# A change to a kernel

A Trainium2 kernel in raw Bass. Each change is traced through the code before it is run; then its result is given, and at the end why.

## The inputs

From the reference program:

~~~python
D_MODEL = 2048
BATCH = 1
SEQ = 256
DEPTH = 1
HEAD_DIM = 128
N_HEADS_DSA = 8
N_HEADS_MOBA = 8
KV_LATENT = 256
IDX_HEADS = 16
IDX_DIM = 64
DSA_TOPK_MAX = 256
MOBA_BLOCK = 256
MOBA_TOPK_MAX = 3
N_MEM = 256
N_HEADS_MEM = 4
D_FF = -(-8 * D_MODEL // (3 * 256)) * 256
ATTN_Q_BLOCK = 128
MOBA_Q_BLOCK = 64
DSA_WIDTH = N_HEADS_DSA * HEAD_DIM
MOBA_WIDTH = N_HEADS_MOBA * HEAD_DIM
MEM_WIDTH = N_HEADS_MEM * HEAD_DIM
SPLIT_SIZES = (DSA_WIDTH, KV_LATENT, IDX_HEADS * IDX_DIM, IDX_DIM, IDX_HEADS,
               MOBA_WIDTH, MOBA_WIDTH, MOBA_WIDTH, D_MODEL, D_MODEL)
IN_WIDTH = sum(SPLIT_SIZES)
ALPHA = (2.0 * DEPTH) ** 0.25
BETA = (8.0 * DEPTH) ** -0.25
LN_EPS = 1e-5
D_MIX = D_MODEL
D_FOURIER = D_MIX // 2
N_FOURIER_GROUPS = 4
FOURIER_GROUP = D_FOURIER // N_FOURIER_GROUPS
D_MLSTM = D_MIX - D_FOURIER
N_MLSTM_HEADS = 4
HEAD_V = D_MLSTM // N_MLSTM_HEADS
HEAD_QK = HEAD_V // 2
D_QK = N_MLSTM_HEADS * HEAD_QK
N_GATES = 4 * N_MLSTM_HEADS
CHUNK = 64
def setup_inputs(seed=0):
    out = dict(first_inputs(seed))
    for name, value in second_inputs(seed + 1).items():
        if name != "x":
            out[name + "_2"] = value
    return out
def setup_inputs(seed=0):
    import zlib
    import numpy as np
    out = dict(_drawn_inputs(seed))
    spreads = {}
    factors = {'b_gate': 8.0,
     'kv_norm_g': 8.0,
     'idx_k_norm_g': 8.0,
     'idx_k_norm_b': 8.0,
     'norm1_w_2': 8.0,
     'mlstm_norm_w_2': 28.144,
     'norm2_w_2': 8.0,
     'b_conv_2': 8.0,
     'norm_f_w_2': 7.681}
    for name, (base, spread) in spreads.items():
        noise = np.random.default_rng([zlib.crc32(name.encode()), seed]).standard_normal(out[name].shape)
        drawn = base * np.exp(spread * noise) if base else spread * noise
        out[name] = __import__('jax').numpy.asarray(drawn.astype(out[name].dtype))
    for name, factor in factors.items():
        out[name] = (out[name] * factor).astype(out[name].dtype)
    return out
~~~

## The kernel

This version passes the check below. Parts that the changes do not touch are left out, as marked.

~~~python
from contextlib import ExitStack
import numpy as np
import concourse.bass as bass
from concourse import mybir
F32 = mybir.dt.float32
F32R = mybir.dt.float32r
BF16 = mybir.dt.bfloat16
I32 = mybir.dt.int32
ALU = mybir.AluOpType
ACT = mybir.ActivationFunctionType
AX_X = mybir.AxisListType.X
P = 128
S = 256
T = S // P
D = 2048
KT = D // P
HD = 128
HEADS = 8
HEADS_MEM = 4
LATENT = 256
IDX_HEADS = 16
IDX_DIM = 64
TOPK = min(256, S // 4)
FF = 5632
FT = FF // P
FC = FF // 512
LH = 4
DV = 256
ADA = 6 * D // P
ALPHA = 2.0 ** 0.25
LN_EPS = 1e-5
# ... lines 32 to 40 stand in the diff
    first = S * kt + skew(n, kt)
    return x[:, first:first + S]
def blocks_of(x, n, b):
    first, step = 2 * b * S + skew(n, 2 * b), S + skew(n, 2 * b + 1) - skew(n, 2 * b)
    return x[:, first:first + 2 * step].rearrange("p (k t) -> p k t", k=2)[:, :, 0:S]
TILES = [("latent", 3), ("q_idx", 8), ("v_moba", 8), ("w_uk", 1), ("w_uv", 1),
         ("qk", 24), ("gate_a", 16), ("gates", 32), ("out1", 16), ("k_mem", 4), ("q_mem", 4), ("v_mem", 4), ("o_mem", 4), ("up1", 8 * FC), ("down1", FT),
         ("lstm_q", 4), ("lstm_gates", 1), ("lstm_k", 4), ("lstm_v", 8), ("lstm_o", 8), ("fourier", 8), ("out2", 16),
         ("up2", 8 * FC), ("down2", FT)]
CHUNKS = [("latent", 1), ("q_idx", 2), ("v_moba", 2), ("w_uk", 2), ("w_uv", 2),
          ("qk", 6), ("gate_a", 4), ("gates", 12), ("k_mem", 1), ("q_mem", 1), ("v_mem", 1), ("up1", 2 * FC), ("lstm_q", 1), ("lstm_gates", 1), ("lstm_k", 1),
          ("lstm_v", 2), ("lstm_o", 2), ("fourier", 2), ("up2", 2 * FC)]
WIDE = [("out1", 16), ("o_mem", 4), ("down1", FT), ("out2", 16), ("down2", FT)]
COLS = [("b_gate", 2 * KT), ("b_ada", ADA), ("norm1", KT), ("norm2", KT), ("norm_m", 8), ("w_conv", 3 * 2 * FT),
# ... lines 55 to 62 left out
CH, _ = starts(CHUNKS)
SRC, _ = starts(WIDE)
# ... lines 65 to 71 left out
        self.eng, self.sem, self.n, self.i, self.per = eng, sem, 0, None, 0
# ... lines 73 to 82 left out
def at(first, i=None, per=0):
    return first if i is None else i * per + first
def two_blocks(nc, x, xt, memt, stream, w_ada, cols, ln_cols, rows, ln_g, ln_b, norm_f, c_row, gate_bias, dft, out, max_store, gate_store):
    with ExitStack() as ctx:
        def sem(name):
            return ctx.enter_context(nc.semaphore(name))
        place = [16512]
        def sb(name, shape, dt=F32, offset=None):
            here = place[0] if offset is None else offset
            if offset is None:
                size = int(np.prod(shape[1:])) * (2 if dt == BF16 else 4)
                place[0] += -(-size // 32) * 32
            return nc.alloc_sbuf_tensor_at(name, shape, dt, offset=here)
        raw = [sb(f"raw{s}", [P, D]) for s in range(4)]
        whi = sb("whi", [P, 4, 1024], F32R)
# ... lines 98 to 107 stand in the diff
        scale_col = sb("scale_col", [P, KT])
        small = sb("small", [P, 128])
        at_pool = place[0] + SHIFT + (at_shi - place[0]) % 1024
        at_pool2 = at_pool + 49152
        shi = sb("shi", [P, 4, S], F32R, at_shi)
        slo = sb("slo", [P, 4, S], F32R, at_shi + 4096)
        gate_row = sb("gate_row", [P, D], F32, at_xhi + 8192)
        gamma_mem = sb("gamma_mem", [P, D], F32, at_xhi)
# ... lines 116 to 128 stand in the diff
        kw = sb("kw", [P, T, IDX_DIM + IDX_HEADS], F32, at_pool + 2048)
        kn = sb("kn", [P, T, 2 * IDX_DIM], F32, at_pool + 3072)
        kc = sb("kc", [P, T, IDX_DIM], F32, at_pool + 4096)
        ksq = sb("ksq", [P, T, IDX_DIM], F32, at_pool + 4608)
        qi = sb("qi", [P, 8, S], F32, at_res)
        idx_r = sb("idx_r", [P, 2, 512], F32, at_res + 8192)
        score = sb("score", [P, T, S], F32, at_res + 12288)
        best8 = sb("best8", [P, T, 8], F32, at_res + 14336)
        wi = sb("wi", [P, T, IDX_HEADS], F32, at_res + 14400)
        kiT = sb("kiT", [P, S], F32, at_res + 14592)
        qs = sb("qs", [P, 2, S], F32, at_res)
        vs = sb("vs", [P, 2, T, HD], F32, at_res + 2048)
        att_ab = sb("att_ab", [P, 2, 384], F32, at_res + 4096)
# ... lines 142 to 144 left out
        sig = sb("sig", [P, 2, 1024], F32, at_res)
        gated_a = sb("gated_a", [P, 1024], F32, at_res + 8192)
        gated_b = sb("gated_b", [P, 1024], F32, at_res + 12288)
        more_hi = {name: sb(f"more_hi_{name}", [P, 4, 1024], F32R, at - SHIFT) for name, at in
                   (("o_mem", at_pool), ("down1", at_pool2 + 16384), ("out2", at_pool2 + 1024), ("down2", at_pool2))}
        more_lo = sb("more_lo", [P, 4, 1024], F32R, at_pool + 16384 - SHIFT)
        place[0] = at_pool2
        kmT = sb("kmT", [P, HEADS_MEM, S])
        vm = sb("vm", [P, T, HEADS_MEM * HD])
        cb = sb("cb", [P, D])
        ada = [sb(f"ada{s}", [P, D]) for s in range(2)]
        gate_a = sb("gate_a", [P, KT, S], F32, place[0] - 2 * 4 * D)
        at_end = place[0]
# ... lines 158 to 164 stand in the diff
        gate_tiles = sb("gate_tiles", [KT, 2, P], F32, place[0])
        row = sb("row", [P, LATENT + 2 * IDX_DIM])
        mod = sb("mod", [P, ADA])
        expo = sb("expo", [P, 4])
# ... lines 169 to 176 stand in the diff
        hid = sb("hid", [P, FT, S], F32, at_pool - SHIFT)
        dhi = sb("dhi", [P, 4, S], F32R, at_pool + 45056 - SHIFT)
        dlo = [sb("dlo1", [P, 4, S], F32R, at_pool2 + 4096 - SHIFT), sb("dlo2", [P, 4, S], F32R, at_pool2 + 28672 + 1024 - SHIFT)]
        silu = sb("silu", [P, 1024], F32, at_pool2 - SHIFT)
        conv = sb("conv", [P, 2, 1024], F32, at_pool2 + 4096)
        gates_in_rows = [gate_row, sb("gate_row2", [P, D], F32, at_pool2 + 20480)]
        xn = sb("xn", [P, T, D], F32, at_pool)
        modulated = sb("modulated", [P, 2, 512], F32, at_pool + 16384)
        so = sb("so", [P, 8, S], F32, at_pool + 16384)
        lq = sb("lq", [P, LH, S], F32, at_pool + 24576)
        lk = sb("lk", [P, LH, S], F32, at_pool + 28672)
        mixT = sb("mixT", [P, KT, S], F32, at_pool + 32768)
        uf = sb("uf", [P, T, 1024], F32, at_pool2)
# ... lines 190 to 212 left out
        ps = ctx.enter_context(nc.psum_tensor("ps", [P, 8, 512], F32))
# ... lines 214 to 245 left out
        hi_ready = sem("hi_ready")
        lo_ready = sem("lo_ready")
        weights_used = sem("weights_used")
        pair_read = [sem(f"pair_read{p}") for p in range(2)]
        x_landed = sem("x_landed")
        xT_landed = [sem(f"xT_landed{q}") for q in range(4)]
        mem_landed = sem("mem_landed")
        mhi_ready = sem("mhi_ready")
        mlo_ready = sem("mlo_ready")
        consts_landed = sem("consts_landed")
        late_landed = sem("late_landed")
        cb_landed = sem("cb_landed")
        cb_ready = sem("cb_ready")
        ln_landed = sem("ln_landed")
# ... lines 260 to 266 stand in the diff
        shi_ready = sem("shi_ready")
        slo_ready = sem("slo_ready")
        var_ready = sem("var_ready")
        rstd_ready = sem("rstd_ready")
        mean_ready = sem("mean_ready")
        sq_ready = sem("sq_ready")
        ln_cols_landed = sem("ln_cols_landed")
        bank_done = sem("bank_done")
        added = sem("added")
        gated_ready = sem("gated_ready")
        shift_ready = sem("shift_ready")
        edge_sq = sem("edge_sq")
        edge_var = sem("edge_var")
        edge_root = sem("edge_root")
# ... lines 281 to 368 left out
        def _(sp):
# ... lines 370 to 381 left out
            for g in range(G // 4 * 4, G):
                sp.wait_ge(lo_ready, 2 * (g - 4) + 2)
                sp.dma_start(raw[g % 4][:], stream[g]).then_inc(raw_landed[g % 4], 16)
            def write(t, k):
                sp.dma_start(out[t * P:(t + 1) * P, cut(k)], xn[:, t, cut(k)]).then_inc(out_landed, 16)
            for k in range(4):
                sp.wait_ge(out_ready, k + 1)
                write(0, k)
            for k in range(2):
                sp.wait_ge(out_ready, 4 + k + 1)
                write(1, k)
                sp.wait_ge(act_out_ready, k + 1)
                write(1, 2 + k)
# ... lines 395 to 401 stand in the diff
            pool.memset(causal[:], 0.0).then_inc(built, 1)
            pool.wait_ge(built, 4)
            pool.affine_select(out=ident[:], in_=ident[:], compare_op=ALU.not_equal, fill=1.0, base=0,
                               pattern=[[-1, P]], channel_multiplier=1).then_inc(built, 1)
            for q0, c0, c1 in ((0, 0, 128), (128, 128, 384)):
                pool.affine_select(out=causal[:, c0:c1], in_=causal[:, c0:c1], compare_op=ALU.is_ge, fill=OUT_OF_SIGHT,
                                   base=q0, pattern=[[-1, c1 - c0]], channel_multiplier=1).then_inc(built, 1)
                pool.iota(iota_i[:, c0:c1], pattern=[[1, c1 - c0]], base=-q0, channel_multiplier=-1).then_inc(built, 1)
            pool.wait_ge(built, 9)
            pool.tensor_copy(dist[:], iota_i[:]).then_inc(built, 1)
            def power(n, w):
                pool.wait_ge(var_ready, n + 1)
                pool.tensor_tensor(rstd(n, 0, w), var(n, 0, w), expo[:, 0:w], ALU.pow).then_inc(rstd_ready, 1)
# ... lines 415 to 432 left out
            for t in range(T):
                for k in range(4):
                    ada_turns(first + 2 + 2 * (up_turns + 4 * t + k), 1, 2)
                    pool.tensor_tensor(res[:, t, cut(k)], res[:, t, cut(k)], gamma_mem[:, cut(k)], ALU.mult).then_inc(mem_scaled, 1)
                    pool.wait_ge(mem_scaled, 4 * t + k + 1)
                    pool.tensor_tensor(res[:, t, cut(k)], res[:, t, cut(k)], beta_mem[:, cut(k)], ALU.add).then_inc(mem_rows_ready, 1)
            ada_turns(first + 2 + 2 * (up_turns + 8), (ADA - first - 2) // 2 - up_turns - 8, 2)
            pool.wait_ge(ada_used, ADA)
            pool.wait_ge(weights_used, through(AT["lstm_q"] - 1))
# ... lines 442 to 471 left out
        def _(act):
# ... lines 473 to 491 left out
            def x_first_upper(b):
                if b % 2 == 0:
                    act.wait_ge(xT_landed[b // 2], 16)
                act.activation(blocks_of(xhi, 1, b), xT[:, 2 * b:2 * b + 2], ACT.Copy).then_inc(xhi_ready, 1)
            def x_upper(n, b0=0, b1=8, bank=0):
                for b in range(b0, b1):
                    act.wait_ge(xT_done, 8 * (n - 2) + b + 1)
                    act.activation(blocks_of(xhi, n, b), ps[:, bank + b].rearrange("p (k t) -> p k t", k=2), ACT.Copy)\
                       .then_inc(xhi_ready, 1)
            def x_upper_scaled(n, b, scale, shift):
# ... lines 502 to 512 left out
                act.activation(blocks_of(xhi, n, b), modulated[:, b % 2].rearrange("p (k t) -> p k t", k=2), ACT.Copy)\
                   .then_inc(xhi_ready, 1)
            def edge_square(e, t, k):
# ... lines 516 to 518 left out
                act.activation(ps[:, 4 * t + k], res[:, t, cut(k)], ACT.Square, bias=shift_of(t) if e < 2 else 0.0,
                               accum_out=square_sums(t, k, 1)).then_inc(edge_sq, 1)
# ... lines 521 to 523 left out
            def normed_squares(t):
                for k in range(4):
                    act.wait_ge(normed[t], k + 1)
                    act.activation(ps[:, 4 * t + k], res[:, t, cut(k)], ACT.Square, accum_out=square_sums(t, k, 1))\
                       .then_inc(edge_sq, 1)
            def centred_rows():
                act.wait_ge(offset_ready, 1)
                for k in range(4):
                    act.activation(res[:, 0, cut(k)], res[:, 0, cut(k)], ACT.Identity, bias=offset_of(0), scale=scale_of(0))\
                       .then_inc(chunk_ready[0], 1)
            def scaled_rows(count):
                act.wait_ge(scale_ready, count)
                for k in range(4):
                    act.activation(xn[:, 0, cut(k)], res[:, 0, cut(k)], ACT.Copy, scale=scale_of(0)).then_inc(chunk_ready[0], 1)
            def root(t, count):
                act.wait_ge(edge_var, count)
# ... lines 540 to 546 left out
            def first_chunk(n, g, scale, shift):
                x_upper_scaled(n, 0, scale, shift)
                x_upper_scaled(n, 1, scale, shift)
                upper(g, halves=(1,))
                upper(g + 1)
                for b in range(2, 8):
                    x_upper_scaled(n, b, scale, shift)
                    upper(g + (b + 2) // 2, halves=(b % 2,))
# ... lines 555 to 585 left out
            act.activation(ckhi[:].rearrange("p c t -> p (c t)"), ps[:, 4], ACT.Copy).then_inc(ckhi_ready, 1)
# ... lines 587 to 609 left out
            for n in range(2):
                read_out(CH["w_uk"] + n, g, tiles4(qk, 24 + 4 * n), half=n + 1)
# ... lines 612 to 615 left out
            g0 = AT["qk"]
            with act.Fori(0, 3) as i:
                for s in range(8):
                    upper(g0 + s + 1, i, 8)
                    if s % 4 == 3:
                        read_out(CH["qk"] + s // 4, g0 + s, qk[:, bass.ds(at(s - 3, i, 8), 4)].rearrange("p k t -> p (k t)"),
                                 i=i, per=8)
            g0, c0 = AT["gate_a"], CH["gate_a"]
            for head in range(HEADS):
                g, q = g0 + 2 * head, head % 4
                for j in range(2):
                    act.activation(qs[:, j], qk[:, 8 * j + head], ACT.Copy).then_inc(qv_ready, 1)
# ... lines 628 to 643 left out
            def gate(n, src, c, i):
# ... lines 645 to 647 left out
                for m in range(4):
                    ins = act.activation(sig[:, n, S * m:S * m + S], src(m), ACT.Sigmoid,
                                         bias=col[:, bass.ds(at(COL["b_gate"] + KT * n + u + m, i, 8), 1)])
# ... lines 651 to 668 left out
            def first_turn(src, hi=shi):
                for s in range(4):
                    act.activation(hi[:, s], src[:, s], ACT.Copy).then_inc(shi_ready, 1)
            def later_turns(name, src, n0, turns, hi=shi):
                g0 = AT[name] + 4 * n0
                def turn(i):
                    for s in range(4):
                        act.activation(hi[:, s], src[:, at(4 * n0 + s, i, 4)], ACT.Copy).then_inc(shi_ready, 1)
# ... lines 677 to 691 left out
            def last_turn(name, src, n0, hi=shi):
                for s in range(4):
                    act.activation(hi[:, s], src[:, 4 * n0 + s], ACT.Copy).then_inc(shi_ready, 1)
# ... lines 695 to 700 left out
            def squares(src, counts, centred, rows=(0, 1), dst=None):
                for t in rows:
                    act.wait_ge(mean_ready if centred else res_ready, counts[t])
                    bias = misc(2 + t) if centred else 0.0
                    act.activation(ps[:, 4 * t:4 * t + 4].rearrange("p b n -> p (b n)") if dst is None else dst[:], src[:, t],
# ... lines 706 to 714 left out
            def mem_upper(part):
                act.wait_ge(mem_landed, 16 * part + 16)
                for q in range(2):
                    k = 8 * part + 4 * q
                    act.activation(mhi[:, k:k + 4], mem_part[:, 4 * q:4 * q + 4], ACT.Copy).then_inc(mhi_ready, 1)
# ... lines 720 to 724 left out
            act.dma_start(res[:], x.rearrange("(t p) d -> p t d", p=P)).then_inc(x_landed, 16)
# ... lines 726 to 731 left out
            squares(res, (1, 2), True, (0,), gate_row)
            g0 = AT["k_mem"]
            upper(g0 + 1)
            squares(res, (1, 2), True, (1,))
# ... lines 736 to 771 left out
            g0, c0 = AT["up1"], CH["up1"]
# ... lines 773 to 778 left out
            first_chunk(3, g0, ln_col, ln_col[:, KT:2 * KT])
# ... lines 780 to 803 left out
            g0 = AT["lstm_q"]
# ... lines 805 to 816 left out
            first_chunk(4, g0, scale_col, mod)
            read_out(CH["lstm_q"], g0 + 3, tiles4(lq, 0))
# ... lines 819 to 888 left out
            g0, c0 = AT["up2"], CH["up2"]
# ... lines 890 to 895 left out
            first_chunk(5, g0, scale_col, mod[:, 3 * KT:4 * KT])
# ... lines 897 to 943 left out
            for k in range(2, 4):
                act.activation(xn[:, 1, cut(k)], xn[:, 1, cut(k)], ACT.Copy, scale=scale_of(1)).then_inc(act_out_ready, 1)
        @block.vector
        def _(dve):
# ... lines 948 to 956 left out
            def x_first_rest(b):
                dve.wait_ge(xhi_ready, b + 1)
                dve.tensor_tensor(blocks_of(xlo, 1, b), xT[:, 2 * b:2 * b + 2], blocks_of(xhi, 1, b).bitcast(F32), ALU.subtract)\
                   .then_inc(xlo_ready, 1)
            def x_rest(n, b0, b1, bank):
                for b in range(b0, b1):
                    dve.wait_ge(xhi_ready, 8 * (n - 1) + b + 1)
                    dve.tensor_tensor(blocks_of(xlo, n, b), ps[:, bank + b].rearrange("p (k t) -> p k t", k=2),
                                      blocks_of(xhi, n, b).bitcast(F32), ALU.subtract)\
# ... lines 966 to 975 left out
            def x_rest_scaled(n, b):
                dve.wait_ge(xhi_ready, 8 * (n - 1) + b + 1)
                dve.tensor_tensor(blocks_of(xlo, n, b), modulated[:, b % 2].rearrange("p (k t) -> p k t", k=2),
                                  blocks_of(xhi, n, b).bitcast(F32), ALU.subtract).then_inc(xlo_ready, 1)
            def first_chunk(n, g, scale, shift):
                x_odd_scaled(n, 1, scale, shift)
                x_rest_scaled(n, 0)
                x_rest_scaled(n, 1)
                rest(g, halves=(1,))
                rest(g + 1, halves=(0,))
                for b in range(2, 8):
                    if b % 2 == 1:
                        x_odd_scaled(n, b, scale, shift)
                    x_rest_scaled(n, b)
                    rest(g + (b + 1) // 2, halves=((b + 1) % 2,))
                rest(g + 4, halves=(1,))
# ... lines 992 to 1045 left out
            dve.tensor_tensor(cklo[:].rearrange("p c t -> p (c t)"), ps[:, 4], ckhi[:].rearrange("p c t -> p (c t)").bitcast(F32),
# ... lines 1047 to 1074 left out
            def best_rounds(n):
                for _ in range(n):
                    order.wait()
                    for t, (work, _, _) in enumerate(seen):
                        order.mark(dve.max(best8[:, t], work))
                    order.wait()
                    for t, (work, _, _) in enumerate(seen):
                        order.mark(dve.match_replace(work, best8[:, t], work, TAKEN))
            g0 = AT["qk"]
# ... lines 1084 to 1103 left out
            c = CH["qk"] + 4
            dve.wait_ge(pair_read[c % 2], reads(c))
            g0 = AT["gate_a"]
            with dve.Fori(0, 2) as i:
                order.enter(i, 24)
                for q in range(4):
# ... lines 1110 to 1132 left out
                    for j in range(2):
                        dve.wait_ge(att_o, at(2 * q + j + 1, i, 8))
                        dve.tensor_scalar(ohi[:, at(8 * j + q, i, 4)], ps[:, 4 + j, 0:S], 1.0, None, ALU.mult).then_inc(att_ohi, 1)
                    for j in range(2):
                        dve.wait_ge(att_ohi, at(2 * q + j + 1, i, 8))
                        dve.tensor_tensor(olo[:, at(8 * j + q, i, 4)], ps[:, 4 + j, 0:S],
                                          ohi[:, at(8 * j + q, i, 4)].bitcast(F32), ALU.subtract).then_inc(att_free, 1)
                order.leave(2)
            def first_turn(name, src, hi=shi, lo=slo):
                for s in range(4):
                    dve.wait_ge(shi_ready, SRC[name] + s + 1)
                    dve.tensor_tensor(lo[:, s], src[:, s], hi[:, s].bitcast(F32), ALU.subtract).then_inc(slo_ready, 1)
# ... lines 1145 to 1149 left out
            def later_turns(name, src, n0, turns, ada0=None, hi=shi, lo=slo):
                g0, k0 = AT[name] + 4 * n0, SRC[name] + 4 * n0
                def turn(i):
                    for s in range(4):
                        dve.wait_ge(shi_ready, at(k0 + s + 1, i, 4))
                        dve.tensor_tensor(lo[:, s], src[:, at(4 * n0 + s, i, 4)], hi[:, s].bitcast(F32), ALU.subtract)\
# ... lines 1156 to 1171 left out
            def last_turn(name, src, n0, hi=shi, lo=slo):
                for s in range(4):
                    dve.wait_ge(shi_ready, SRC[name] + 4 * n0 + s + 1)
                    dve.tensor_tensor(lo[:, s], src[:, 4 * n0 + s], hi[:, s].bitcast(F32), ALU.subtract).then_inc(slo_ready, 1)
# ... lines 1176 to 1196 left out
            def add_rows(g):
                for t in range(T):
# ... lines 1199 to 1202 left out
                    order.mark(dve.scalar_tensor_tensor(out=res[:, t], in0=res[:, t], scalar=ALPHA,
# ... lines 1204 to 1207 left out
            def norm_rows(job, beside):
                dve.wait_ge(ln_landed, 32)
                for t in range(T):
                    dve.wait_ge(sq_ready, t + 1)
                    dve.tensor_scalar(var(job + t), misc(4 + t), 1.0 / D, LN_EPS, ALU.mult, ALU.add).then_inc(var_ready, 1)
                    order.mark(dve.scalar_tensor_tensor(out=res[:, t], in0=res[:, t], scalar=misc(2 + t), in1=gamma[:],
# ... lines 1214 to 1217 left out
                    for d0, d1 in ((0, D),) if t == 0 else ((0, D // 2), (D // 2, D)):
                        dve.scalar_tensor_tensor(out=res[:, t, d0:d1], in0=res[:, t, d0:d1], scalar=rstd(job + t),
# ... lines 1220 to 1225 left out
            def add_bank(e, t, k, g):
                bank_ready(e, t, k, g)
                dve.scalar_tensor_tensor(out=res[:, t, cut(k)], in0=res[:, t, cut(k)], scalar=ALPHA, in1=ps[:, 4 * t + k],
# ... lines 1229 to 1249 left out
            def centred_variance(t, squared):
                dve.wait_ge(edge_sq, squared - 1)
# ... lines 1252 to 1256 left out
                dve.wait_ge(edge_sq, squared)
                dve.scalar_tensor_tensor(out=spread(t), in0=square_sums(t, 3, 1), scalar=1.0 / D, in1=scratch(t, 3), op0=ALU.mult,
                                         op1=ALU.subtract).then_inc(edge_var, 1)
            def mean_square(t, squared):
                dve.wait_ge(edge_sq, squared - 1)
# ... lines 1262 to 1265 left out
                dve.wait_ge(edge_sq, squared)
                dve.scalar_tensor_tensor(out=spread(t), in0=square_sums(t, 3, 1), scalar=1.0 / D, in1=scratch(t, 3), op0=ALU.mult,
                                         op1=ALU.add).then_inc(edge_var, 1)
            def scale_from_root(t, count):
                dve.wait_ge(edge_root, count)
# ... lines 1271 to 1278 left out
                dve.wait_ge(scale_ready, count)
            def offset_from_scale(t):
                dve.tensor_tensor(offset_of(t), minus_mean(t), scale_of(t), ALU.mult).then_inc(offset_ready, 1)
            def gated(e, t, k, g, gate_row):
                bank_ready(e, t, k, g)
                dve.tensor_tensor(xn[:, t, cut(k)], ps[:, 4 * t + k], gate_row[:, cut(k)], ALU.mult).then_inc(gated_ready, 1)
            def add_gated(e, t, k):
                dve.wait_ge(gated_ready, 8 * (e - 2) + 4 * t + k + 1)
                dve.tensor_tensor(res[:, t, cut(k)], res[:, t, cut(k)], xn[:, t, cut(k)], ALU.add).then_inc(added, 1)
# ... lines 1288 to 1296 left out
            def scales(first, norm):
                dve.scalar_tensor_tensor(out=scale_col[:], in0=mod[:, first:first + KT], scalar=1.0,
                                         in1=col[:, COL[norm]:COL[norm] + KT], op0=ALU.add, op1=ALU.mult).then_inc(mod_ready, 1)
            def mem_rest(part):
                for q in range(2):
                    k = 8 * part + 4 * q
                    dve.wait_ge(mhi_ready, 2 * part + q + 1)
                    dve.tensor_tensor(mlo[:, k:k + 4], mem_part[:, 4 * q:4 * q + 4], mhi[:, k:k + 4].bitcast(F32), ALU.subtract)\
# ... lines 1305 to 1348 left out
            g0, c0, n0 = AT["up1"], CH["up1"], 4 * ADA_OUT + 4
            def centre(k):
                dve.tensor_scalar(res[:, 1, cut(k)], res[:, 1, cut(k)], minus_mean(1), scale_of(1), ALU.add, ALU.mult)\
# ... lines 1352 to 1370 left out
            first_chunk(3, g0, ln_col, ln_col[:, KT:2 * KT])
# ... lines 1372 to 1397 left out
            scales(KT, "norm1")
            g0 = AT["lstm_q"]
            dve.wait_ge(mem_rows_ready, 8)
            dve.wait_ge(ln_landed, 96)
            def scaled_rows():
                for k in range(4):
                    dve.tensor_scalar(xn[:, 1, cut(k)], res[:, 1, cut(k)], scale_of(1), None, ALU.mult).then_inc(chunk_ready[1], 1)
            def widen(t, k, squared):
                dve.wait_ge(edge_sq, squared)
                order.mark(dve.scalar_tensor_tensor(out=res[:, t, cut(k)], in0=res[:, t, cut(k)], scalar=minus_mean(t),
                                                    in1=gamma[:, cut(k)], op0=ALU.add, op1=ALU.mult))
            def normalise(t):
                order.wait()
                for k in range(4):
                    dve.scalar_tensor_tensor(out=res[:, t, cut(k)], in0=res[:, t, cut(k)], scalar=scale_of(t), in1=beta[:, cut(k)],
# ... lines 1413 to 1441 left out
            first_chunk(4, g0, scale_col, mod)
# ... lines 1443 to 1536 left out
            def mirrored(h):
# ... lines 1538 to 1541 left out
                for first, cos0, sin0, count in ((1, 0, half - 1, half), (2, half + 1, 0, half - 1)):
                    cos, sin = cosines[:, :, cos0:cos0 + count], sines[:, :, sin0:sin0 + count]
# ... lines 1544 to 1546 left out
            for n in range(4):
                g = AT["lstm_o"] + 4 * n
                rest(g + 1)
                if n == 0:
                    dve.wait_ge(g_cols_T, 1)
                    dve.tensor_copy(lcols[:].rearrange("p a n -> p (a n)"), ps[:, 6, 0:32]).then_inc(g_cols, 1)
                    dve.tensor_copy(gate_tiles[:], ps[0:KT, 6, P:3 * P].rearrange("p (n q) -> p n q", n=2)).then_inc(gate_tiles_ready, 1)
# ... lines 1554 to 1587 left out
            scales(4 * KT, "norm2")
            last_turn("out2", mixT, 3)
            dve.wait_ge(gate_landed[0], 16)
            g0, c0 = AT["up2"], CH["up2"]
# ... lines 1592 to 1603 left out
            first_chunk(5, g0, scale_col, mod[:, 3 * KT:4 * KT])
            dve.memset(misc(40), 0.0).then_inc(conv_done, 1)
            def side_taps(q, side, i):
# ... lines 1607 to 1610 left out
                bank = pair(c0 + q)
                to, fro = (1, 0) if side == 0 else (0, 1)
                for m in range(4):
                    tap = at(COL["w_conv"] + 4 * FT * side + FT * q + m, i, 4)
                    ins = dve.scalar_tensor_tensor(
                        out=conv[:, q, S * m + to:S * m + to + S - 1], in0=bank[:, S * m + fro:S * m + fro + S - 1],
# ... lines 1617 to 1650 left out
            first_gated(3, G - 1, gates_in_rows[1])
            mean_square(0, 36)
            scale_from_root(0, 9)
            for k in range(4):
                dve.scalar_tensor_tensor(out=xn[:, 0, cut(k)], in0=res[:, 0, cut(k)], scalar=scale_of(0), in1=gamma[:, cut(k)],
                                         op0=ALU.mult, op1=ALU.mult).then_inc(out_ready, 1)
            for k in range(4):
                second_gated(3, k, G - 1, gates_in_rows[1])
                dve.wait_ge(added, 8 * 3 + 4 + k + 1)
                dve.tensor_tensor(xn[:, 1, cut(k)], res[:, 1, cut(k)], gamma[:, cut(k)], ALU.mult).then_inc(weighted, 1)
            mean_square(1, 40)
            scale_from_root(1, 10)
            for k in range(2):
# ... lines 1664 to 1672 stand in the diff
                if b >= 4:
                    pe.wait_ge(xlo_ready, 8 * (n - 1) + b - 3)
                for f in range(2):
                    k = 2 * b + f
# ... lines 1677 to 1691 stand in the diff
            def blocks_in(hi, lo):
                return (lambda kt: hi[:, kt]), (lambda kt: lo[:, kt])
            def bank_pair(c, i=None, per=0):
                if c >= 2:
                    pe.wait_ge(pair_read[c % 2], at(c // 2, i, per))
            def product(g, half, c, form, left, k0, ks, width, first, last, i=None, per=0, fresh=None):
                h = 2 * g + half
                if fresh is not None:
                    pe.wait_ge(xlo_ready, 8 * (fresh - 1) + (k0 + ks + 1) // 2)
                pe.wait_ge(lo_ready, at(h + 1, i, 2 * per))
                hi, lo = (w[:, h % 4, 0:ks * width].rearrange("p (k n) -> p k n", k=ks) for w in (whi, wlo))
                lhi, llo = left
                for k in range(ks):
                    kt = k0 + k
                    begins, ends = first and k == 0, last and k == ks - 1
                    for m in range(width // P if form == "T" else T):
                        for n, (w, a) in enumerate(((hi, lhi), (hi, llo), (lo, lhi))):
                            if form == "T":
                                o = ps[:, 2 * (c % 2) + m // 2, S * (m % 2):S * (m % 2) + S]
                                ins = pe.matmul(o, w[:, k, P * m:P * m + P], a(kt), start=begins and n == 0 and m % 2 == 0,
                                                stop=ends and n == 2, skip_group_check=True)
                            else:
                                o = ps[:, 2 * (c % 2) + m, 0:width]
                                ins = pe.matmul(o, a(kt)[:, P * m:P * m + P], w[:, k, :], start=begins and n == 0,
                                                stop=ends and n == 2, skip_group_check=True)
# ... lines 1717 to 1725 left out
            def wide_tile(g, k, s, i=None, left=(shi, slo), first=False, reads_of=(), rows_first=False):
# ... lines 1727 to 1735 left out
                for n_step, (half, t) in enumerate(steps):
# ... lines 1737 to 1745 left out
                    for a, w in ((hi, whi), (hi, wlo), (lo, whi)):
                        for n in range(2):
                            ins = pe.matmul(ps[:, 4 * t + 2 * half + n], a[:, s, P * t:P * t + P],
                                            w[:, h % 4, 512 * n:512 * n + 512], start=first and a is hi and w is whi, stop=False,
                                            skip_group_check=True)
# ... lines 1751 to 1756 left out
            def first_two(g, k, left, reads_of):
                hi, lo = left
                steps = [(1, 0, 0), (1, 1, 0), (1, 0, 1), (0, 1, 0), (0, 0, 0), (1, 1, 1), (0, 0, 1), (0, 1, 1)]
                for n_step, (t, half, s) in enumerate(steps):
# ... lines 1761 to 1767 left out
                    for m, (a, w) in enumerate(((hi, whi), (hi, wlo), (lo, whi))):
                        for n in range(2):
                            ins = pe.matmul(ps[:, 4 * t + 2 * half + n], a[:, s, P * t:P * t + P],
                                            w[:, h % 4, 512 * n:512 * n + 512], start=s == 0 and m == 0, stop=False,
                                            skip_group_check=True)
# ... lines 1773 to 1776 left out
            def last_four(name, g, k, left):
# ... lines 1778 to 1785 left out
                def step(t, s, n, a, w, m):
                    return pe.matmul(ps[:, 4 * t + n], a[:, s, P * t:P * t + P], w[:, 512 * (n % 2):512 * (n % 2) + 512],
                                     start=begins and s == 0 and m == 0, stop=s == 3 and m == 2, skip_group_check=True)
# ... lines 1789 to 1808 left out
                        if n == 3 or (n == 1 and s < 3):
                            ins.then_inc(weights_used, 1)
                        elif s == 3:
                            ins.then_inc(bank_done, 1)
            def wide(name, turns, left=(shi, slo), reads_of=(), rows_first=False):
                g0, k0 = AT[name], SRC[name]
                if turns > 1:
                    if name == "down2":
                        first_two(g0, k0, left, reads_of)
                    for s in range(2 if name == "down2" else 0, 4):
                        wide_tile(g0 + s, k0 + s, s, None, left, s == 0, reads_of, s == 0 and rows_first)
                    with pe.Fori(0, turns - 1 if name == "out1" else turns - 2) as i:
                        for s in range(4):
# ... lines 1822 to 1829 stand in the diff
                        n == 5, fresh=1)
            g, c = AT["q_idx"], CH["q_idx"]
            bank_pair(c)
            for s in range(4):
                for half in range(2):
                    product(g + s, half, c, "T", tokens(1), 4 * s + 2 * half, 2, 512, s == 0 and half == 0, s == 3 and half == 1)
                if s == 2:
                    pe.wait_ge(built, 5)
                    pe.wait_ge(ck_ready, 2)
                    for k in range(2):
                        for t in range(T):
                            ins = pe.transpose(ps[:, 4, S * k + P * t:S * k + P * t + P], ckv[:, t, P * k:P * k + P], ident[:])
                    ins.then_inc(small_T, 1)
# ... lines 1843 to 1850 left out
            for s in range(8):
# ... lines 1852 to 1856 left out
                for t in range(T):
                    for h in (2 * s, 2 * s + 1):
                        r0 = IDX_DIM * (h % 2)
                        ins = pe.matmul(ps[:, 4 + h % 4, S * t:S * t + S], qi[r0:r0 + IDX_DIM, s, P * t:P * t + P],
                                        kiT[r0:r0 + IDX_DIM, :], start=True, stop=True, skip_group_check=True)
# ... lines 1862 to 1866 left out
            for name, form in (("w_uk", "T"), ("w_uv", "N")):
                for half in range(2):
                    bank_pair(CH[name] + half)
                    product(AT[name], half, CH[name] + half, form, blocks_in(ckhi, cklo), 0, 2, 512, True, True)
            with pe.Fori(0, 3) as i:
                for q in range(2):
                    chunk(AT["qk"] + 4 * q, CH["qk"] + q, "T", tokens(1), i=i, per=8, chunks=1)
            pe.wait_ge(idx_relu, IDX_HEADS)
            g0, c0 = AT["gate_a"], CH["gate_a"]
            with pe.Fori(0, 2) as i:
                for q in range(4):
# ... lines 1878 to 1880 left out
                    for n in range(4):
                        product(g0 + 2 * q + n // 2, n % 2, c, "T", tokens(1), 8 * (q % 2) + 2 * n, 2, 512, q % 2 == 0 and n == 0,
                                q % 2 == 1 and n == 3, i, 8)
                        if n == 0:
                            pe.wait_ge(qv_ready, at(4 * q + 4, i, 16))
                            pe.wait_ge(att_free, at(2 * q + 1, i, 8))
                            for j, k0 in enumerate((24, 16)):
                                key = qk[:, at(k0 + q, i, 4)]
                                pe.matmul(ps[:, 4 + j, 0:128], qs[:, j, 0:128], key[:, 0:128], start=True, stop=True,
                                          skip_group_check=True)
                                pe.matmul(ps[:, 4 + j, 128:384], qs[:, j, 128:256], key, start=True, stop=True,
                                          skip_group_check=True).then_inc(att_scores, 1)
# ... lines 1893 to 1899 left out
                        if n == 3:
                            for j in range(2):
                                pe.wait_ge(att_pT_ready, at(2 * q + j + 1, i, 8))
                                pe.matmul(ps[:, 4 + j, 0:S], vs[:, j, 0], att_pT[:, j, 0:256], start=True, stop=False,
                                          skip_group_check=True)
                                pe.matmul(ps[:, 4 + j, P:S], vs[:, j, 1], att_pT[:, j, 256:384], start=False, stop=True,
                                          skip_group_check=True).then_inc(att_o, 1)
# ... lines 1907 to 1911 left out
            with pe.Fori(0, 2) as i:
                for unit in range(2):
                    g, c = g0 + 8 * unit, c0 + 3 * unit
                    chunk(g, c, "T", blocks_in(ohi, olo), 2, 0, i, 16, 3, beside=heads_beside)
                    chunk(g + 2, c + 1, "T", tokens(1), i=i, per=16, chunks=3)
                    chunk(g + 6, c + 2, "T", blocks_in(ohi, olo), 2, 8, i, 16, 3)
            wide("out1", 4, reads_of=(c0 + 10, c0 + 11))
            def queries_beside(half):
                if half in (6, 7):
                    pe.wait_ge(res_ready, 3)
                    for b in range(4 * half - 24, 4 * half - 20):
                        if b >= 4:
                            pe.wait_ge(xlo_ready, 8 + b - 3)
                        for f in range(2):
                            k = 2 * b + f
                            for t in range(T):
                                ins = pe.transpose(ps[:, 4 + b % 4, S * f + P * t:S * f + P * t + P], res[:, t, P * k:P * k + P],
                                                   ident[:])
                        ins.then_inc(xT_done, 1)
            def scores_beside(half):
                if half == 0:
                    pe.wait_ge(pair_read[CH["q_mem"] % 2], reads(CH["q_mem"]))
                    for h in range(HEADS_MEM):
                        for t in range(T):
                            ins = pe.matmul(ps[:, 4 + h, S * t:S * t + S], qmT[:, h, P * t:P * t + P], kmT[:, h], start=True,
                                            stop=True, skip_group_check=True)
# ... lines 1938 to 1946 left out
                                                   mem_p[:, h, S * t + P * k:S * t + P * k + P], ident[:])
                        ins.then_inc(m_T, 1)
            pe.wait_ge(mean_ready, 1)
            pe.wait_ge(mlo_ready, 4)
            chunk(AT["k_mem"], CH["k_mem"], "T", blocks_in(mhi, mlo), beside=queries_beside)
            chunk(AT["q_mem"], CH["q_mem"], "T", tokens(2), fresh=2)
            spare = 2 * (CH["q_mem"] % 2)
            chunk(AT["v_mem"], CH["v_mem"], "N", blocks_in(mhi, mlo), beside=scores_beside)
            pe.wait_ge(pair_read[CH["v_mem"] % 2], reads(CH["v_mem"]))
            for h in range(HEADS_MEM):
                pe.wait_ge(m_pT, h + 1)
                for k in range(2):
                    ins = pe.matmul(ps[:, 4 + h, 0:S], vm[:, k, HD * h:HD * h + HD], mem_pT[:, h, S * k:S * k + S],
# ... lines 1960 to 1972 stand in the diff
                product(g, half, c, "T", tokens(4), 8 * half, 8, P, half == 0, half == 1)
            chunk(AT["lstm_k"], CH["lstm_k"], "T", tokens(4))
            chunk(AT["lstm_v"], CH["lstm_v"], "N", tokens(4))
            chunk(AT["lstm_v"] + 4, CH["lstm_v"] + 1, "N", tokens(4))
            def gate_columns():
                pe.wait_ge(g_floor, 1)
                for n, src in enumerate((g_a, g_m)):
                    for d in range(2):
                        for t in range(T):
                            q = 16 * n + 8 * d + 4 * t
                            pe.transpose(ps[:, 6, q:q + LH], src[:, d, P * t:P * t + P], ident[0:LH, 0:LH])
                for n, first in enumerate((2 * KT, 5 * KT)):
                    ins = pe.transpose(ps[0:KT, 6, P + P * n:P + P * n + P], mod[:, first:first + KT], ident[:])
                ins.then_inc(g_cols_T, 1)
            def l_products(h):
# ... lines 1988 to 1991 left out
                for st in range(T):
                    ins = pe.matmul(ps[:, 5, S * st:S * st + S], lk[:, h, P * st:P * st + P], lq[:, h], start=True, stop=True,
                                    skip_group_check=True)
                ins.then_inc(l_st, 1)
            def l_values(h):
                pe.wait_ge(l_p, h + 1)
                for d in range(2):
                    for t in range(T):
                        mine = [b for b in BLOCKS if b[0] == d and b[2] <= P * t < b[3]]
                        for n, (_, st, t0, _, c0) in enumerate(mine):
                            q = c0 + P * t - t0
                            ins = pe.matmul(ps[:, 4 + 2 * d + t, 0:DV + 1], lp[:, q:q + P], lv[:, st, h, 0:DV + 1], start=n == 0,
                                            stop=n == len(mine) - 1, skip_group_check=True)
# ... lines 2005 to 2023 left out
            def f_tokens(h):
                c = CH["fourier"] + h // 2
                pe.wait_ge(pair_read[c % 2], reads(c))
                for f in range(2):
                    o = ps[:, bank_of(h), S * f:S * f + S]
                    for part in range(2):
                        left = uf[:, part, S * h + P * f:S * h + P * f + P]
                        if part == 0:
                            ins = pe.matmul(o[:, 64:192], left, dftc[:, 512:640], start=f == 0, stop=f == 1, skip_group_check=True)
                        else:
                            for outer in range(2):
                                ins = pe.matmul(o[:, 192 * outer:192 * outer + 64], left, dftc[:, 640 + 64 * outer:704 + 64 * outer],
                                                start=False, stop=f == 1, skip_group_check=True)
                ins.then_inc(f_first, 1)
            def f_width(h):
                pe.wait_ge(f_halved, h + 1)
                for part, k0, width in ((0, 0, P + 1), (1, P + 1, P - 1)):
                    for fo in range(2):
                        o = 2 * (P + 1) * part + width * fo
                        ins = pe.matmul(ps[:, bank_of(h), o:o + width], dftc[:, 2 * P * part + P * fo:2 * P * part + P * fo + P],
                                        fa[h][:, fo, k0:k0 + width], start=part + fo == 0, stop=part + fo == 2,
                                        skip_group_check=True)
                ins.then_inc(f_second, 1)
            f_tokens(0)
            f_tokens(1)
            l_values(LH - 1)
            f_tokens(2)
            f_tokens(3)
            f_width(0)
            f_width(1)
            f_width(2)
            f_width(3)
# ... lines 2056 to 2062 stand in the diff
                    chunk(AT["up2"] + 8 + 4 * q, CH["up2"] + 2 + q, "T", tokens(5), i=i, per=8, chunks=1)
            wide("down2", FC, (dhi, dlo[1]), (CH["up2"] + 2 * FC - 2, CH["up2"] + 2 * FC - 1))
def tiles_by_chunk(w):
    k, n = w.shape
    return w.reshape(k // 512, 4, P, n // 512, 512).transpose(3, 0, 2, 1, 4).reshape(n // 512, k // 512, P, D)
def tiles_of_latent(w):
    return w.reshape(2, P, 2, 512).transpose(1, 2, 0, 3).reshape(1, P, D)
def tile_of_gates(w):
    out = np.zeros((P, KT, 4, 32), w.dtype)
    out[..., 0:LH] = w.reshape(KT, P, 4, LH).transpose(1, 0, 2, 3)
    return out.reshape(1, P, D)
def weight_stream(a):
    flat = lambda w: w.reshape(-1, P, D)
# ... lines 2076 to 2085 left out
    up1 = tiles_by_chunk(a["w_ffn_in"][0])
    up1 = np.concatenate([up1[:FC], up1[FC:]], axis=1)
    up2 = tiles_by_chunk(a["w_up_2"])
    up2 = np.concatenate([up2[:FC], up2[FC:]], axis=1)
    few = LATENT + IDX_DIM + IDX_HEADS
    latent = np.zeros((6, P, 1024), w_in.dtype)
    rows = np.concatenate([o["c_kv"], o["k_idx"]], axis=1).reshape(KT, P, few)
    for k in range(KT):
# ... lines 2094 to 2098 left out
    parts = [
# ... lines 2100 to 2103 left out
        flat(tiles_by_chunk(o["ga"])), flat(gates), flat(a["w_out"][0]), flat(kv[0]), flat(tiles_by_chunk(a["w_q_mem"][0])), flat(kv[1]), flat(a["w_o_mem"][0]), flat(up1),
        flat(a["w_ffn_out"][0]), flat(tiles_by_chunk(w_in2[:, 1024:1536])), tile_of_gates(w_in2[:, 4096:4112]), flat(tiles_by_chunk(w_in2[:, 1536:4096])),
        flat(tiles_by_chunk(w_in2[:, 0:1024])), flat(w_out2), flat(up2), flat(a["w_down_2"]),
    ]
    return np.concatenate(parts, axis=0)
def kernel(**inputs):
# ... lines 2110 to 2114 left out
    def blocks_of_tokens(v):
        return v.reshape(S, KT, P).transpose(2, 1, 0)
# ... lines 2117 to 2155 left out
~~~

## The check

Each version is built for the chip and then run in the instruction-level simulator with its race detector on. The run must end, and the outputs must be finite and agree with the reference within bounds. A version can fail by a data race, a semaphore race, a deadlock, NaN or inf, wrong values, a read of memory that it has not written, or a refusal by the build. The simulator fills memory that was never written with NaN and refuses most reads of bytes that still belong to an earlier tile.

## Change 1, to the kernel above

~~~diff
--- before.py
+++ after.py
@@ -32,9 +32,10 @@
 RMS_EPS = 1e-6
 OUT_OF_SIGHT = -1e30
 TAKEN = -3e38
-SHIFT = 64
+SHIFT = 128
+BEHIND = 16
 APART = 256
-SKEW = [(112,)] * 6
+SKEW = [(112,), (112,), (16,), (112,), (120,), (96,)]
 def skew(n, kt):
     return SKEW[n][min(kt, len(SKEW[n]) - 1)] // 4
 def block_of(x, n, kt):
@@ -98,10 +99,10 @@
         wlo = sb("wlo", [P, 4, 1024], F32R)
         at_shi = place[0]
         at_xhi = place[0]
-        xhi = sb("xhi", [P, KT * S + 112 // 4], F32R)
+        xhi = sb("xhi", [P, KT * S + 128 // 4], F32R)
         at_xlo = at_xhi + 4 * KT * S + APART
         place[0] = at_xlo
-        xlo = sb("xlo", [P, KT * S + 112 // 4], F32R)
+        xlo = sb("xlo", [P, KT * S + 128 // 4], F32R)
         at_res = place[0]
         res = sb("res", [P, T, D])
         col = sb("col", [P, NCOL])
@@ -116,13 +117,17 @@
         beta_mem = sb("beta_mem", [P, D], F32, at_xhi + 8192)
         gamma = sb("gamma", [P, D], F32, at_xlo)
         beta = sb("beta", [P, D], F32, at_xlo + 8192)
-        qk = sb("qk", [P, 32, S], F32, at_pool)
-        ohi = sb("ohi", [P, 16, S], F32R, at_pool)
-        olo = sb("olo", [P, 16, S], F32R, at_pool + 16384)
+        def behind(name, blocks, at, dt=F32R):
+            lead = (32 - BEHIND) // 4
+            tile = sb(name, [P, lead + blocks * S], dt, at - 32)
+            return tile[:, lead:lead + blocks * S].rearrange("p (k t) -> p k t", t=S)
+        qk = behind("qk", 32, at_pool, F32)
+        ohi = behind("ohi", 16, at_pool)
+        olo = behind("olo", 16, at_pool + 16384)
         vall = sb("vall", [P, T, D], F32, at_pool + 32768)
         xT = sb("xT", [P, KT, S], F32, at_pool + 32768)
-        mhi = sb("mhi", [P, KT, S], F32R, at_pool)
-        mlo = sb("mlo", [P, KT, S], F32R, at_pool + 16384)
+        mhi = behind("mhi", KT, at_pool)
+        mlo = behind("mlo", KT, at_pool + 16384)
         mem_part = sb("mem_part", [P, KT // 2, S], F32, at_xhi + 8192)
         merged = sb("merged", [P, KT, S], F32, at_pool + 32768)
         ckv = sb("ckv", [P, T, LATENT], F32, at_pool)
@@ -158,7 +163,6 @@
         place[0] += 4096
         ident = sb("ident", [P, P])
         ones = sb("ones", [P, P])
-        warm = sb("warm", [P, 512], BF16)
         dist = sb("dist", [P, 384])
         causal = sb("causal", [P, 384])
         chosen = sb("chosen", [P, 384])
@@ -169,8 +173,8 @@
         ln_col = sb("ln_col", [P, 2 * KT])
         edge = sb("edge", [P, 64])
         assert place[0] <= 229344, place[0]
-        ckhi = sb("ckhi", [P, 2, S], F32R, at_pool + 8192)
-        cklo = sb("cklo", [P, 2, S], F32R, at_pool + 10240)
+        ckhi = behind("ckhi", 2, at_pool + 8192)
+        cklo = behind("cklo", 2, at_pool + 10240)
         qmT = sb("qmT", [P, HEADS_MEM, S], F32, at_pool + 32768)
         mem_p = sb("mem_p", [P, HEADS_MEM, T * S], F32, at_pool + 32768 + 8192)
         mem_pT = sb("mem_pT", [P, HEADS_MEM, T * S], F32, at_xhi + 8192)
@@ -260,7 +264,6 @@
         ada_landed = [sem(f"ada_landed{s}") for s in range(2)]
         ada_used = sem("ada_used")
         built = sem("built")
-        warm_built = sem("warm_built")
         xT_done = sem("xT_done")
         xhi_ready = sem("xhi_ready")
         xlo_ready = sem("xlo_ready")
@@ -395,7 +398,6 @@
             sp.wait_ge(out_landed, 16 * 4 * T)
         @block.gpsimd
         def _(pool):
-            pool.memset(warm[:], 1.0).then_inc(warm_built, 1)
             pool.memset(ident[:], 0.0).then_inc(built, 1)
             pool.memset(ones[:], 1.0).then_inc(built, 1)
             pool.memset(expo[:], -0.5).then_inc(built, 1)
@@ -1664,9 +1666,6 @@
                 dve.tensor_scalar(xn[:, 1, cut(k)], xn[:, 1, cut(k)], scale_of(1), None, ALU.mult).then_inc(out_ready, 1)
         @block.tensor
         def _(pe):
-            def keep_busy(count, bank=0):
-                for _ in range(count):
-                    pe.matmul(ps[:, bank], warm[:, 0:P], warm[:], start=True, stop=True, skip_group_check=True)
             def transposed_block(n, src, b):
                 for t in range(T):
                     pe.wait_ge(chunk_ready[t], 4 * (n - 3) + b // 2 + 1)
@@ -1677,15 +1676,12 @@
                     for t in range(T):
                         ins = pe.transpose(ps[:, 4 + b % 4, S * f + P * t:S * f + P * t + P], src[:, t, P * k:P * k + P], ident[:])
                 ins.then_inc(xT_done, 1)
-            def first_chunk(n, name, src, squared, waiting):
+            def first_chunk(n, name, src):
                 def blocks_beside(half):
                     if half + 2 < 8:
                         transposed_block(n, src, half + 2)
-                pe.wait_ge(edge_sq, squared)
-                keep_busy(waiting)
                 transposed_block(n, src, 0)
                 transposed_block(n, src, 1)
-                keep_busy(7)
                 chunk(AT[name], CH[name], "T", tokens(n), fresh=n, beside=blocks_beside)
             def tokens(n):
                 return (lambda kt: block_of(xhi, n, kt)), (lambda kt: block_of(xlo, n, kt))
@@ -1822,8 +1818,6 @@
                             wide_tile(g0 + 4 + s, k0 + 4 + s, s, i, left)
                 if name != "out1":
                     last_four(name, g0 + 4 * turns - 4, k0 + 4 * turns - 4, left)
-            pe.wait_ge(warm_built, 1)
-            keep_busy(22, 7)
             g, c = AT["latent"], CH["latent"]
             for n in range(6):
                 product(g + n // 2, n % 2, c, "N", tokens(1), 3 * n, min(3, KT - 3 * n), LATENT + IDX_DIM + IDX_HEADS, n == 0,
@@ -1960,13 +1954,13 @@
                                     start=k == 0, stop=k == 1, skip_group_check=True)
                 ins.then_inc(m_o, 1)
             wide("o_mem", 1)
-            first_chunk(3, "up1", res, 4, 14)
+            first_chunk(3, "up1", res)
             chunk(AT["up1"] + 4, CH["up1"] + 1, "T", tokens(3))
             with pe.Fori(0, FC - 1) as i:
                 for q in range(2):
                     chunk(AT["up1"] + 8 + 4 * q, CH["up1"] + 2 + q, "T", tokens(3), i=i, per=8, chunks=1)
             wide("down1", FC, (dhi, dlo[0]), (CH["up1"] + 2 * FC - 2, CH["up1"] + 2 * FC - 1))
-            first_chunk(4, "lstm_q", xn, 17, 54)
+            first_chunk(4, "lstm_q", xn)
             g, c = AT["lstm_gates"], CH["lstm_gates"]
             bank_pair(c)
             for half in range(2):
@@ -2056,7 +2050,7 @@
             l_transposed(LH - 1)
             pe.wait_ge(f_read, 2 * LH)
             wide("out2", 4, rows_first=True)
-            first_chunk(5, "up2", xn, 28, 20)
+            first_chunk(5, "up2", xn)
             chunk(AT["up2"] + 4, CH["up2"] + 1, "T", tokens(5))
             with pe.Fori(0, FC - 1) as i:
                 for q in range(2):
~~~

### Trace

1. The diff, hunk by hunk.
 - Constants: `SHIFT` 64 to 128, new `BEHIND = 16`, and `SKEW` becomes per pass (bytes 112, 112, 16, 112, 120, 96 for n = 0..5).
 - `xhi` and `xlo`: tail of 28 elements becomes 32.
 - `behind(...)`: `qk`, `ohi`, `olo`, `mhi`, `mlo`, `ckhi`, `cklo` become views starting 16 bytes below their old nominal offset.
 - `warm`, `warm_built` and the gpsimd memset are removed.
 - `keep_busy` is removed in all places, with `pe.wait_ge(warm_built, 1)` and `pe.wait_ge(edge_sq, squared)`. `first_chunk` on PE loses two parameters, and its three calls change to match.

2. Does the address map still fit? `xhi` is followed by `place[0] = at_xlo`, with `at_xlo = at_xhi + 16384 + 256`, so its size does not move the cursor. `xlo` was 16384+112 = 16496, rounded to 16512; it is now 16384+128 = 16512. `at_res` is therefore unchanged. `at_pool` and `at_pool2` rise by 64. Removing `warm` frees 512*2 = 1024 bytes. The end falls by 960 bytes, so the assertion at 229344 holds if it held before.

3. Do the skewed blocks stay inside the tile? `skew` gives 28, 28, 4, 28, 30, 24 elements. The last access of `blocks_of` for b = 7, n = 4 is first = 3584+30, step = 256, slice end 3614+512 = 4126. The tile has 4096+32 = 4128 elements, so it is in bounds. Middle, n = 2, b = 3: 1540 to 2052. `block_of` with kt = 15, n = 4 ends at 4126 as well. Writer, rest and reader all use the same n: `blocks_of(xhi, n, b)` on ACT, `blocks_of(xlo, n, b)` on DVE, `tokens(n)` on PE. `fresh=n` agrees with these.

4. Does a different skew create a new overlap? `shi` and `slo` lie at `at_xhi`..+8192, `gate_row`, `mem_part`, `beta_mem` and `mem_pT` at +8192. Block 7 spans 7168+skew to 8192+skew. With 112 it crossed into the upper half already; with 16, 120 or 96 it crosses as well. Each block k overlaps 1024-byte cells k and k+1 for every skew from 16 to 120, so the set of cells touched is unchanged. `xhi` ends at most at 16384+120, below `at_xlo` at 16384+256. `xlo` ends at 16384+120 of 16512, below `res`. The cell sets match, which closes this for the printed aliases.

5. What does `behind` yield? lead = (32-16)/4 = 4 elements; the tile starts at `at - 32`, the view at `at - 16`. For `qk`: at_pool-16 to at_pool+32752; `vall`, `xT` and `merged` start at +32768. `ohi` ends at 16368, where `olo` begins. `mhi` and `mlo` likewise; `ckhi` is 8176..10224 and `cklo` 10224..12272. Below `at_pool` there are at least 128 spare bytes after `small`, since `at_pool = place[0] + SHIFT + ...`. The four lead elements are never accessed, so nothing unwritten is read there.

6. Does `qk` now meet other live tiles? `ohi` block 8j+q coincides with `qk` block 8j+q, and `olo` block 8j+q with `qk` block 16+8j+q, as all moved by the same 16 bytes. `ckv` ends at 2048, while `qk` block 2 starts at 2032, and `kn` ends at 4096 while block 4 starts at 4080. Blocks 0..3 are written together from the first `read_out(CH["qk"] ...)`, so `kn` was already overwritten by an earlier group. PE issues the `ckv` transposes ahead of the `qk` chunks; the remaining early users are partly in omitted lines. The early writes from `w_uk`, blocks 24..31, start at 24560, well beyond `cklo`.

7. And the `- SHIFT` tiles? `more_hi_o_mem` slot s covers 4096s-128 to 4096s+3968. `mhi` block 4s+4 starts at 4096(s+1)-16, above that end, so slot s touches blocks 4s-1..4s+3, as it did with 64. `more_lo` starts at 16256 and touches the tail of `mhi` block 15, as it did at 16320. `hid` ends where `dhi` begins; `dhi` ends at at_pool2-128, where `silu` begins; `silu` ends at 3968, where `dlo1` begins. `dlo2` starts at 29568 past `at_pool2`, above `gate_row2`, which ends at 28672. `more_hi_down2` spans -128 to 16256 and meets `silu` and both `conv` halves slot for slot as before. `more_hi_out2` starts at 896 instead of 960; the tiles of lines 190 to 212 are left out, so nothing can be said of them at those 64 bytes.

8. Are the views legal where they are used? They are indexed as `qk[:, bass.ds(...)]`, `ohi[:, at(8 * j + q, i, 4)]`, `ckhi[:].rearrange("p c t -> p (c t)")`, `.bitcast(F32)`. The inner pair is contiguous (steps 256 and 1), so merging works. Slicing a rearranged pattern already occurs in `blocks_of`. A register index on such a view is the one new form; access patterns are sliced dynamically in the language, so it should lower. Starts are multiples of 4 bytes, which is the element alignment that the Trainium skill's SBUF page requires. Dim 0 still steps one row.

9. Does removing `pe.wait_ge(edge_sq, squared)` uncover a PSUM conflict? ACT writes squares to `ps[:, 4 * t + k]`, banks 0..7. PE then transposes into banks 4..7 and the chunk writes two of banks 0..3. The Trainium skill's PSUM page treats two engines on one bank and quadrant as a collision, so an order is needed. `transposed_block` waits `chunk_ready[t]` at 4*(n-3)+b//2+1 for both t. For n = 3, b = 0: value 1 on both. `chunk_ready[0]` comes from `centred_rows`, after `offset_ready`, after `scale_of(0)`, after `edge_var`, which DVE gives only after `dve.wait_ge(edge_sq, squared)`. Row 1 uses `scale_of(1)`, which follows its own four squares in the same chain. For n = 4 the waits are 5 and the source is `scaled_rows`; for n = 5 they are 9. Thus all the squares are finished before the first transpose. The old waits of 4, 17 and 28 guarded only the filler on bank 0.

10. Did the filler leave anything that is needed? `keep_busy` wrote banks 0 and 7 with `start=True`; real groups begin with `start=begins and n == 0 and m % 2 == 0`, which clears the bank's bits, and odd m overwrites where the bit is clear. No print shows a reader of the filler's result. The name `warm` has no remaining use in printed lines. The printed `built` counts (4, 5, 9) never included `warm_built`, and the gpsimd memset's removal leaves them intact.

11. Weighing. No fault was followed to a failure. Ranked suspicions: the omitted tiles beside `more_hi_out2`, then the register index on a `behind` view. The riskiest new access is the PE transpose into bank 4 without the `edge_sq` wait; `pe.wait_ge(chunk_ready[t], 4 * (n - 3) + b // 2 + 1)` closes it. The forecast is that the version passes.

Verdict before the run: it passes the check (chance of passing: 84 in 100).

### Result

The version passed the check. It also gave the right result on a Trainium2 chip.

## Why change 1 passed

A near version read memory that it had not written, or went out of bounds:

~~~text
RuntimeError: Attempt to read data for sbuf tensor qk_68 (id: 25) accessed memory that's potentially conflicting with
  - ohi_69 (line 96, 
~~~

From that version to this one:

~~~diff
--- before.py
+++ after.py
@@ -118,9 +118,9 @@
         gamma = sb("gamma", [P, D], F32, at_xlo)
         beta = sb("beta", [P, D], F32, at_xlo + 8192)
-        def behind(name, blocks, at):
+        def behind(name, blocks, at, dt=F32R):
             lead = (32 - BEHIND) // 4
-            tile = sb(name, [P, lead + blocks * S], F32R, at - 32)
+            tile = sb(name, [P, lead + blocks * S], dt, at - 32)
             return tile[:, lead:lead + blocks * S].rearrange("p (k t) -> p k t", t=S)
-        qk = sb("qk", [P, 32, S], F32, at_pool)
+        qk = behind("qk", 32, at_pool, F32)
         ohi = behind("ohi", 16, at_pool)
         olo = behind("olo", 16, at_pool + 16384)
~~~

The risky place is the in-place reuse of `qk` by the head loop. DVE writes `ohi[:, at(8 * j + q, i, 4)]`, and the matching `olo` block, over `qk` blocks whose own head is finished. This works only if the blocks lie exactly on one another. The line `qk = behind("qk", 32, at_pool, F32)` gives `qk` the same 16-byte displacement: `ohi` block k covers `qk` block k, and `olo` block k covers block 16+k.

In the near version `ohi` and `olo` were already displaced, but `qk` still began at `at_pool`. `ohi` block 8, written for head 0, then starts at 8176, inside `qk` block 7, which ends at 8192. Block 7 is head 7's query, read much later by `act.activation(qs[:, j], qk[:, 8 * j + head], ACT.Copy)`. `olo` blocks 0 and 8 likewise start 16 bytes inside `qk` blocks 15 and 23, head 7's other query and one of its keys.

The message says a read of `qk_68` met memory conflicting with `ohi_69`. The reading instruction is not printed, so block 7 is the likely pair. The overlap rule comes from the code's offsets, and the refusal from the message. Wrong head 7 data on a chip is likely for the near version, not run.

The trace in hindsight. The forecast was right. The deciding step is 6: "as all moved by the same 16 bytes" is exactly what the near version lacked. It did not say that unequal displacement would reach head 7's blocks, and step 11 ranked the transposes as riskier. Step 6's early users, step 7's tiles beside `more_hi_out2` and part of step 9's chain (the calls that order the squares) rested on left-out lines. The passing run shows no fault there in the simulator, and the chip gave the right result. It also settles step 8's doubt: a register index on a `behind` view builds and runs.

To carry over. When a tile that overwrites another in place, block by block, is displaced by a few bytes, check that the overwritten tile moves equally; otherwise each written block cuts into the neighbouring block, which may belong to a head not yet processed.
